# Transformer block with local and dilated attention, gated embedding and squared-ReLU feed-forward

A Trainium2 kernel in Tile, and a series of changes to it. Each change is traced through the code, then its result is given.

The kernel projects queries, keys and values, runs eight windowed heads with a sink and eight dilated heads, and then applies an output projection, a layer norm, a gated per-layer embedding, a squared-ReLU feed-forward and a second layer norm. Each fp32 operand of the main matrix products is split into a `hi` and a `lo` float32r tile, and three TensorE products are summed in PSUM. Half of the output projection, the gate and both feed-forward products go through `strassen`, a seven-product Winograd scheme over four k pieces, with PSUM chains "a", "b" and "c" and weights in the `wp` tags "r", "q", "k" and "g". Activation factors 1 to 7 sit in `s1h` to `s7l`, two slots per tag, and intermediate results pass through DRAM tiles such as `h_d`, `s_d` and `z_d`. Dependencies between tiles, DRAM tiles included, are tracked and turned into semaphore waits, and a tile whose tag has no free slot waits for an earlier tile's last reader.

## The inputs

The reference program's inputs, by name, type and shape:

~~~text
x: float32 [1, 512, 2048]
p: float32 [1, 1, 512, 256]
positions: int32 [1, 512]
w_in: float32 [1, 2048, 4608]
sink_a: float32 [1, 8]
gn_a: float32 [1, 1024]
gn_b: float32 [1, 1024]
w_o: float32 [1, 2048, 2048]
ln1_g: float32 [1, 2048]
ln1_b: float32 [1, 2048]
w1: float32 [1, 2048, 8192]
w2: float32 [1, 8192, 2048]
w_ple: float32 [1, 256, 2048]
w_ple_gate: float32 [1, 2048, 2048]
ln2_g: float32 [1, 2048]
ln2_b: float32 [1, 2048]
~~~

## The kernel

This version passes the check below.

~~~python
import math
from contextlib import ExitStack
import numpy as np
import concourse.bass as bass
import concourse.tile as tile
from concourse import mybir
from concourse.masks import make_identity
from concourse._compat import with_exitstack
F32 = mybir.dt.float32
R32 = mybir.dt.float32r
I32 = mybir.dt.int32
AF = mybir.ActivationFunctionType
ALU = mybir.AluOpType
P = 128
S = 512
D = 2048
NT = D // P
HD = 128
NQ = S // P
FF = 8192
FC = 1024
NFC = FF // FC
PLE = 256
ALPHA = 2.0 ** 0.25
LN_EPS = 1e-5
RMS_EPS = 1e-6
NEG = -1e30
SCALE = HD ** -0.5
THETA = 500000.0
PAT = ((128, 1), (512, 4), (2048, 16))
WIN = 128
@with_exitstack
def block_kernel(ctx: ExitStack, tc: tile.TileContext, xT, xn, pT, positions, w_in, w_o, w_gate, w_ple,
                 w1, w2, vecs, lnb, sink, mask_a, mask_b, rot, out):
    nc = tc.nc
    const = ctx.enter_context(tc.tile_pool(name="const", bufs=1))
    st = ctx.enter_context(tc.tile_pool(name="st", bufs=4))
    dr = ctx.enter_context(tc.tile_pool(name="dr", bufs=1, space=bass.MemoryType.DRAM))
    wp = ctx.enter_context(tc.tile_pool(name="wp", bufs=1))
    xpc = tc.tile_pool(name="xp", bufs=1)
    xp = xpc.__enter__()
    p1 = tc.tile_pool(name="p1", bufs=1, side="right")
    ph1 = p1.__enter__()
    pool = {"x": (xp, 32), "q": (ph1, 12), "ss": (ph1, 2)}
    pus = tc.tile_pool(name="pu", bufs=4, space=bass.MemoryType.PSUM)
    pss = tc.tile_pool(name="ps", bufs=4, space=bass.MemoryType.PSUM, side="right")
    ps = {"u": pus.__enter__(), "s": pss.__enter__()}
    def t_f(name, tag, dt=F32, rows=P):
        pl, n = pool[tag]
        return pl.tile([rows, S], dt, name=name, tag=tag, bufs=n)
    def w_tile(name, tag, shape=(P, 1024), dt=F32):
        return wp.tile(list(shape), dt, name=name, tag=tag, bufs=WB[tag])
    def pair(name, tag="c"):
        return w_tile(name, tag, (P, 2, S))
    def block(name, tag="g"):
        return w_tile(name, tag, (P, 4, HS))
    def bank(name="u", bufs=4):
        return ps[name].tile([P, S], F32, name=name, tag=name, bufs=bufs)
    def split(src, name, tag):
        hi = t_f(name + "h", tag, R32)
        lo = t_f(name + "l", tag, R32)
        nc.scalar.activation(hi, src, AF.Copy)
        nc.vector.tensor_tensor(lo, src, hi.bitcast(F32), op=ALU.subtract)
        return hi, lo
    def w_load(src, tag):
        t = w_tile("w" + tag, tag)[:, :src.shape[1]]
        (nc.gpsimd if tag == "k" else nc.sync).dma_start(t, src)
        return t
    def w_split(t):
        n = t.shape[1]
        hi = w_tile("wh", "wh", dt=R32)[:, :n]
        lo = w_tile("wl", "wl", dt=R32)[:, :n]
        nc.scalar.activation(hi, t, AF.Copy)
        nc.vector.tensor_tensor(lo, t, hi.bitcast(F32), op=ALU.subtract)
        return hi, lo
    def mm3(o, w, a, start, stop):
        wh, wl = w
        ah, al = a
        nc.tensor.matmul(o, wh, ah, start=start, stop=False)
        nc.tensor.matmul(o, wh, al, start=False, stop=False)
        nc.tensor.matmul(o, wl, ah, start=False, stop=stop)
    def piece_mm(o, raw, acts, k0):
        wh, wl = w_split(raw)
        for j in range(raw.shape[1] // P):
            k = k0 + j
            c = slice(j * P, (j + 1) * P)
            mm3(o, (wh[:, c], wl[:, c]), acts[k], k == 0, k == NT - 1)
    def unit(src, acts, mid=None):
        o = bank()
        for g in range(2):
            piece_mm(o, w_load(src[:, g * 1024:(g + 1) * 1024], "r"), acts, 8 * g)
            if g == 0 and mid:
                mid()
        return o
    def group(srcs, acts, n, then):
        os = [bank() for _ in srcs]
        for g in range(0, NT, 4 * n):
            for u, (o, src) in enumerate(zip(os, srcs)):
                raw = w_load(src[:, g * P:(g + 4 * n) * P], "r")
                then(g, u)
                piece_mm(o, raw, acts, g)
        return os
    y_d = dr.tile([NT, P, S], F32, name="y_d")
    h_d = dr.tile([2, 4, P, 4, HS], F32, name="h_d")
    ple_d = dr.tile([2, 4, P, 2, S], F32, name="ple_d")
    z_d = dr.tile([2, 4, P, 2, S], F32, name="z_d")
    s_d = dr.tile([NFC, 7, P, 4, HS], F32, name="s_d")
    ident = const.tile([P, P], F32, name="ident")
    make_identity(nc, ident)
    ones = const.tile([P, 1], F32, name="ones")
    nc.vector.memset(ones, 1.0)
    vec = const.tile([P, 3, NT], F32, name="vec")
    nsink = const.tile([P, 8], F32, name="nsink")
    snk = const.tile([P, 8], F32, name="snk")
    ma = w_tile("ma", "q")[:, :640]
    mb = w_tile("mb", "q")[:, :896]
    x_hl = [None] * NT
    x_at = {(0, 0): range(4), (0, 1): (4,), (0, 2): (5,), (0, 3): (6, 7)}
    x_at.update({(4, u): (8 + 2 * u, 9 + 2 * u) for u in range(4)})
    def load_x(g, u):
        for k in x_at.get((g, u), ()):
            r = t_f("xr", "q")
            nc.sync.dma_start(r, xT[k])
            x_hl[k] = split(r, "x", "x")
    os0 = group([w_in[u] for u in range(4)], x_hl, 1, load_x)
    nc.gpsimd.dma_start(vec, vecs)
    nc.gpsimd.dma_start(snk, bass.AP(tensor=sink.tensor, offset=sink.offset, ap=[[0, P], [1, 8]]))
    nc.sync.dma_start(ma, mask_a)
    nc.sync.dma_start(mb, mask_b)
    nc.vector.tensor_scalar(nsink, snk, -1.0, None, op0=ALU.mult)
    cosr = ph1.tile([32, S], F32, name="cosr")
    sinr = ph1.tile([32, S], F32, name="sinr")
    rc = const.tile([32, 2], F32, name="rc")
    nc.gpsimd.dma_start(rc, rot)
    pi = t_f("pi", "q", I32, 32)
    nc.gpsimd.dma_start(pi, bass.AP(tensor=positions.tensor, offset=positions.offset, ap=[[0, 32], [1, S]]))
    ang = t_f("ang", "q", F32, 32)
    nc.vector.tensor_copy(ang, pi)
    nc.vector.tensor_scalar(ang, ang, rc[:, 0:1], None, op0=ALU.mult)
    qi = t_f("qi", "q", I32, 32)
    qf = t_f("qf", "q", F32, 32)
    nc.vector.tensor_scalar(qi, ang, 1.0 / (2 * math.pi), None, op0=ALU.mult)
    nc.vector.tensor_copy(qf, qi)
    for c in PI2:
        nc.vector.scalar_tensor_tensor(ang, qf, -c, ang, op0=ALU.mult, op1=ALU.add)
    for lim, op in ((math.pi, ALU.is_gt), (-math.pi, ALU.is_lt)):
        nc.vector.tensor_scalar(qf, ang, lim, None, op0=op)
        for c in PI2:
            s = -c if lim > 0 else c
            nc.vector.scalar_tensor_tensor(ang, qf, s, ang, op0=ALU.mult, op1=ALU.add)
    nc.vector.tensor_scalar(ang, ang, PI_LO, -PI_LO, op0=ALU.min, op1=ALU.max)
    nc.scalar.activation(sinr, ang, AF.Sin)
    nc.vector.tensor_scalar(qf, ang, -1.0, None, op0=ALU.mult)
    nc.vector.tensor_tensor(qf, qf, ang, op=ALU.max)
    nc.vector.tensor_scalar(qf, qf, -1.0, math.pi / 2, op0=ALU.mult, op1=ALU.add)
    nc.scalar.activation(cosr, qf, AF.Sin)
    nc.vector.tensor_scalar(sinr, sinr, rc[:, 1:2], None, op0=ALU.mult)
    swap = [(i + 16) % 32 for i in range(32)]
    def rope_split(o):
        raw = t_f("qr", "q")
        nc.scalar.activation(raw, o, AF.Copy)
        sw = t_f("sw", "q", F32, 32)
        nc.vector.stream_shuffle(sw, raw[:32], swap)
        nc.vector.tensor_tensor(sw, sw, sinr, op=ALU.mult)
        nc.vector.tensor_tensor(raw[:32], raw[:32], cosr, op=ALU.mult)
        nc.vector.tensor_tensor(raw[:32], raw[:32], sw, op=ALU.add)
        return split(raw, "q", "q")
    def v_copy(o):
        raw = t_f("vr", "q")
        nc.scalar.activation(raw, o, AF.Copy)
        return raw
    def v_split(raw):
        pt = bank("s")
        for i in range(NQ):
            nc.tensor.transpose(pt[:, i * P:(i + 1) * P], raw[:, i * P:(i + 1) * P], ident)
        return split(pt, "v", "q")
    SPAN = {True: [(0, NQ)] * NQ, False: [(0, 2), (0, 3), (1, 3), (2, 2)]}
    KEYS = {True: [(b, 0, NQ) for b in range(NQ)],
            False: [(0, 0, 2), (3, 2, 4), (1, 0, 3), (2, 1, 4)]}
    class Head:
        def __init__(self, h, wide):
            self.h, self.wide = h, wide
            self.mask = mb if wide else ma
        def scores(self, q, k):
            wide = self.wide
            mx = st.tile([P, NQ], F32, name="mx")
            self.e = []
            for i, (k0, nk) in enumerate(SPAN[wide]):
                o = bank("s")[:, :nk * P]
                qs = slice(i * P, (i + 1) * P)
                kr = slice(k0 * P, (k0 + nk) * P)
                mm3(o, (q[0][:, qs], q[1][:, qs]), (k[0][:, kr], k[1][:, kr]), True, True)
                if i % 2 == 0:
                    es = pair("e")
                e = es[:, i % 2, :nk * P]
                off = (384 if wide else 256) + (k0 - i) * P
                nc.vector.tensor_tensor_reduce(e, o, self.mask[:, off:off + nk * P], 1.0, -3e38,
                                               op0=ALU.add, op1=ALU.max, accum_out=mx[:, i:i + 1])
                self.e.append(e)
            nm = st.tile([P, NQ], F32, name="nm")
            if wide:
                nc.vector.tensor_scalar(nm, mx, -SCALE, None, op0=ALU.mult)
            else:
                h = self.h
                nc.vector.tensor_scalar(nm, mx, -SCALE, nsink[:, h:h + 1], op0=ALU.mult, op1=ALU.min)
                sk = st.tile([P, NQ], F32, name="sk")
                nc.scalar.activation(sk, nm, AF.Exp, bias=snk[:, h:h + 1])
            den = st.tile([P, NQ], F32, name="den")
            rd = st.tile([P, NQ], F32, name="rd")
            for i, e in enumerate(self.e):
                nc.scalar.activation(e, e, AF.Exp, bias=nm[:, i:i + 1], scale=SCALE, accum_out=den[:, i:i + 1])
            if not wide:
                nc.vector.tensor_tensor(den, den, sk, op=ALU.add)
            nc.vector.reciprocal(rd, den)
            for i, e in enumerate(self.e):
                nc.vector.tensor_scalar(e, e, rd[:, i:i + 1], None, op0=ALU.mult)
        def turn(self):
            self.p = ph, pl = ph1.tile([P, NQ, S], R32, name="ph"), ph1.tile([P, NQ, S], R32, name="pl")
            for i, (k0, nk) in enumerate(SPAN[self.wide]):
                pt = bank("s").rearrange("p (a b) -> p a b", b=P)[:, :nk]
                for j in range(nk):
                    nc.tensor.transpose(pt[:, j], self.e[i][:, j * P:(j + 1) * P], ident)
                c = slice(i * P, (i + 1) * P)
                nc.scalar.activation(ph[:, k0:k0 + nk, c], pt, AF.Copy)
                nc.vector.tensor_tensor(pl[:, k0:k0 + nk, c], pt, ph[:, k0:k0 + nk, c].bitcast(F32),
                                        op=ALU.subtract)
        def values(self, v, ss, os):
            ph, pl = self.p
            o = bank("s")
            keys = KEYS[self.wide]
            for n, (b, q0, q1) in enumerate(keys):
                c = slice(q0 * P, q1 * P)
                r = slice(b * P, (b + 1) * P)
                mm3(o[:, c], (v[0][:, r], v[1][:, r]), (ph[:, b, c], pl[:, b, c]), n == 0, n == NQ - 1)
            if self.h % 2 == 0:
                os.append(pair("o", "k" if self.wide else "g"))
            ot = os[-1][:, self.h % 2]
            nc.scalar.activation(ot, o, AF.Copy)
            if ss is None:
                ss = t_f("ss", "ss")
                nc.scalar.activation(ss, o, AF.Square)
            else:
                sq = t_f("sq", "q")
                nc.scalar.activation(sq, o, AF.Square)
                nc.vector.tensor_tensor(ss, ss, sq, op=ALU.add)
            return ss
    def col_sums(o, src, i0):
        for i in range(NQ):
            nc.tensor.matmul(o[:, i0 + i:i0 + i + 1], src[:, i * P:(i + 1) * P], ones,
                             start=True, stop=True)
    def rsqrt(r, v):
        n = list(v.shape)
        a = st.tile(n, I32, name="ra")
        nc.vector.tensor_scalar(a, v.bitcast(I32), 1, None, op0=ALU.arith_shift_right)
        nc.vector.tensor_scalar(r.bitcast(I32), a, -1.0, float(0x5F3759DF), op0=ALU.mult, op1=ALU.add)
        t = st.tile(n, F32, name="rt")
        for _ in range(3):
            nc.vector.tensor_tensor(t, r, r, op=ALU.mult)
            nc.vector.scalar_tensor_tensor(t, t, -0.5, v, op0=ALU.mult, op1=ALU.mult)
            nc.vector.scalar_tensor_tensor(r, t, 1.5, r, op0=ALU.add, op1=ALU.mult)
    def spread(o, cols):
        for i in range(NQ):
            nc.tensor.matmul(o[:, i * P:(i + 1) * P], cols[:, i:i + 1].to_broadcast([P, P]), ident,
                             start=True, stop=True)
    def rms_stats(ss):
        so = bank("s")
        col_sums(so, ss, 0)
        v = st.tile([P, NQ], F32, name="v")
        nc.vector.tensor_scalar(v, so[:, :NQ], 1.0 / 1024, RMS_EPS, op0=ALU.mult, op1=ALU.add)
        r = st.tile([P, NQ], F32, name="r")
        rsqrt(r, v)
        return r
    def rms_scale(os, r, g0):
        ro = bank("s")
        spread(ro, r)
        rb = t_f("rb", "ss")
        nc.scalar.activation(rb, ro, AF.Copy)
        for j, o in enumerate(os):
            for i in range(2):
                g = g0 + 2 * j + i
                nc.vector.scalar_tensor_tensor(o[:, i], o[:, i], vec[:, 0, g:g + 1], rb, op0=ALU.mult, op1=ALU.mult)
            k = g0 + 2 * j
            nc.sync.dma_start(y_d[k:k + 2].rearrange("k p s -> p k s"), o)
    oA, oB = [], []
    ssA = ssB = None
    kA = [rope_split(os0[0]), rope_split(os0[2])]
    rA = [v_copy(os0[1]), v_copy(os0[3])]
    vA = []
    H, Q = [], []
    def early(h):
        if h == 0:
            vA.extend(v_split(r) for r in rA)
        if h >= 2:
            H[h - 2].turn()
        if 1 <= h <= 8:
            H.append(Head(h - 1, False))
            H[-1].scores(Q[h - 1], kA[(h - 1) // 4])
    def late(h):
        nonlocal ssA
        ssA = H[h].values(vA[h // 4], ssA, oA)
    for h in range(8):
        o = unit(w_in[4 + h], x_hl, lambda: early(h))
        Q.append(rope_split(o))
        if h >= 2:
            late(h - 2)
    V = None
    for h in range(8):
        w = w_in[12 + 3 * h:15 + 3 * h]
        hd = Head(h, True)
        def k_mid():
            nonlocal V
            if h == 0:
                early(8)
            else:
                V = v_split(V)
        def q_mid():
            nonlocal rA
            if h == 0:
                early(9)
            if h == 1:
                rA = rms_stats(ssA)
        k = rope_split(unit(w[0], x_hl, k_mid))
        if h == 0:
            late(6)
        else:
            last.turn()
        q = rope_split(unit(w[1], x_hl, q_mid))
        if h == 0:
            late(7)
        else:
            ssB = last.values(V, ssB, oB)
        o = unit(w[2], x_hl, (lambda: hd.scores(q, k)) if h < 7 else None)
        V = v_copy(o)
        last = hd
        if h == 1:
            rms_scale(oA, rA, 0)
    xpc.__exit__(None, None, None)
    sac = tc.tile_pool(name="sa", bufs=2)
    sa = sac.__enter__()
    hd.scores(q, k)
    g_d = dr.tile([2, 4, P, 2, S], F32, name="g_d")
    def embed(g, p, bank, pair_of):
        wh, wl = w_split(w_load(w_ple[g], "r"))
        for th in range(2):
            e = pair_of(th)
            for i in range(2):
                o = bank()
                t = 2 * th + i
                c = slice(t * P, (t + 1) * P)
                for k in range(2):
                    d = slice(k * S, (k + 1) * S)
                    mm3(o, (p[k][0][:, c], p[k][1][:, c]), (wh[:, d], wl[:, d]), k == 0, k == 1)
                nc.scalar.activation(e[:, i], o, AF.Copy)
            nc.scalar.dma_start(ple_d[th, g], e)
    p_hl = []
    for k in range(2):
        r = t_f("pr", "q")
        nc.sync.dma_start(r, pT[k])
        p_hl.append(split(r, "p", "q"))
    def s_tile(name, tag, shape=(P, 4, HS), dt=F32):
        pl = sa if tag[1] in "1567" else sb
        return pl.tile(list(shape), dt, name=name, tag=tag, bufs=2)
    def put(sg, p, src, key=None):
        hi, lo = (s_tile(f"s{p}{c}", f"s{p}{c}", dt=R32) for c in "hl")
        nc.scalar.activation(hi, src, AF.Copy)
        nc.vector.tensor_tensor(lo, src, hi.bitcast(F32), op=ALU.subtract)
        sg[key or p] = hi, lo
    sy = [{}, {}]
    def y_block(g, i, tag="g"):
        x = block("qh", tag)
        k0 = 8 * (i % 2) + 4 * g
        c = slice((i // 2) * HS, (i // 2 + 1) * HS)
        nc.sync.dma_start(x, y_d[k0:k0 + 4, :, c].rearrange("k p t -> p k t"))
        return x
    def plain(nh, kh, o, steps=range(4)):
        for k in steps:
            wh, wl = w_split(w_load(w_o[0, 2 * kh + nh, k], "r"))
            for j in range(2):
                i = 2 * (k % 2) + j
                c = slice(j * S, (j + 1) * S)
                for t in range(NQ):
                    ah, al = sy[k // 2][((1, 2), (21, 4))[t // 2][kh]]
                    x = slice((t % 2) * P, (t % 2 + 1) * P)
                    first, end = k == j == 0, j == 1 and k == 3
                    nc.tensor.matmul(o[t], ah[:, i, x], wh[:, c], start=first, stop=False)
                    nc.tensor.matmul(o[t], al[:, i, x], wh[:, c], start=False, stop=False)
                    nc.tensor.matmul(o[t], ah[:, i, x], wl[:, c], start=False, stop=end)
    zs = {}
    def x_load(th, n, z):
        nc.scalar.dma_start(z, xn[th * HS:(th + 1) * HS, n * S:(n + 1) * S].rearrange("(t p) s -> p t s", p=P))
    def plain_out(nh, kh, o):
        for th in range(2):
            if kh == 0:
                zs[th, nh] = pair("xt", "g")
                x_load(th, nh, zs[th, nh])
            z = zs[th, nh]
            for i in range(2):
                if kh == 0:
                    nc.vector.scalar_tensor_tensor(z[:, i], z[:, i], ALPHA, o[2 * th + i], op0=ALU.mult, op1=ALU.add)
                else:
                    nc.vector.tensor_tensor(z[:, i], z[:, i], o[2 * th + i], op=ALU.add)
            if kh:
                take_stats(th, nh, z)
    bs = [st.tile([P, 4, nc.vector.BN_STATS_DIM], F32, name=f"bs{t}", bufs=1) for t in range(NQ)]
    def take_stats(th, n, z):
        for i in range(2):
            nc.vector.bn_stats(bs[2 * th + i][:, n], z[:, i])
    def row_stats(th):
        mv = st.tile([P, 2, nc.vector.BN_AGGR_DIM], F32, name="mv")
        for i in range(2):
            nc.vector.bn_aggr(mv[:, i], bs[2 * th + i])
        v = st.tile([P, 2], F32, name="v2")
        nc.vector.tensor_scalar(v, mv[:, :, 1], LN_EPS, None, op0=ALU.add)
        r = st.tile([P, 2], F32, name="r2")
        rsqrt(r, v)
        return mv, r
    for g in range(2):
        put(sy[g], 1, y_block(g, 0, "c"))
        put(sy[g], 7, y_block(g, 2, "c"), 21)
    embed(0, p_hl, bank, lambda th: pair("pe", "g"))
    V = v_split(V)
    embed(1, p_hl, bank, lambda th: pair("pe", "g"))
    hd.turn()
    o = [bank() for _ in range(NQ)]
    plain(0, 0, o, range(1))
    ssB = hd.values(V, ssB, oB)
    plain(0, 0, o, range(1, 2))
    rB = rms_stats(ssB)
    plain(0, 0, o, range(2, 4))
    plain_out(0, 0, o)
    rms_scale(oB, rB, 8)
    o = [bank() for _ in range(NQ)]
    plain(1, 0, o)
    plain_out(1, 0, o)
    p1.__exit__(None, None, None)
    pss.__exit__(None, None, None)
    sbc = tc.tile_pool(name="sb", bufs=2, side="right")
    sb = sbc.__enter__()
    ps["c"] = ps["pt"] = ctx.enter_context(tc.tile_pool(name="pc", bufs=1, space=bass.MemoryType.PSUM, side="right"))
    for g in range(2):
        put(sy[g], 2, y_block(g, 1, "c"))
        put(sy[g], 4, y_block(g, 3, "c"))
    def y_sums(g):
        x = y_block(g, 3, "c")
        y = y_block(g, 2, "c")
        nc.vector.tensor_tensor(x, x, y, op=ALU.add)
        put(sy[g], 5, x)
        z = y_block(g, 0, "c")
        nc.vector.tensor_tensor(x, x, z, op=ALU.subtract)
        put(sy[g], 6, x)
        nc.vector.tensor_tensor(y, z, y, op=ALU.subtract)
        put(sy[g], 7, y)
        y = y_block(g, 1, "c")
        nc.vector.tensor_tensor(y, y, x, op=ALU.subtract)
        put(sy[g], 3, y)
    o = [bank() for _ in range(NQ)]
    plain(0, 1, o, range(2))
    y_sums(0)
    plain(0, 1, o, range(2, 4))
    y_sums(1)
    plain_out(0, 1, o)
    pus.__exit__(None, None, None)
    ps["a"] = ps["b"] = ctx.enter_context(tc.tile_pool(name="pa", bufs=1, space=bass.MemoryType.PSUM))
    def chain(c):
        return ps[c].tile([P, 2, S], F32, name=c, tag=c, bufs=1)
    def pt_bank(shape=(P, S)):
        return ps["pt"].tile(list(shape), F32, name="pt", tag="pt", bufs=2)
    o = chain("c")
    o = [o[:, 0], o[:, 1], pt_bank(), pt_bank()]
    plain(1, 1, o)
    plain_out(1, 1, o)
    def factors(g, sg):
        q = {}
        def get(*ks):
            for i in ks:
                q[i] = block("qh")
                nc.sync.dma_start(q[i], h_d[g, i])
        def b2():
            get(0, 2)
            nc.vector.tensor_tensor(q[2], q[0], q[2], op=ALU.subtract)
            put(sg, 7, q[2])
        def b3():
            get(1, 3)
            nc.vector.tensor_tensor(q[1], q[1], q[3], op=ALU.subtract)
            nc.vector.tensor_tensor(q[1], q[1], q[2], op=ALU.add)
            put(sg, 3, q[1])
        return [b2, b3, lambda: put(sg, 4, q[3])]
    def f_factors(m, sg):
        at = {False: {}, True: {}}
        for p in range(1, 8):
            for g in range(2):
                def step(p=p, g=g):
                    x = block("qs", "q")
                    nc.sync.dma_start(x, s_d[2 * m + g, p - 1])
                    put(sg[g], p, x)
                late = p in LATE
                at[late].setdefault(LATE[p][g] if late else STEPS.index((p, 2 * g + 1)) + 2, []).append(step)
        return at
    def strassen(src, sg, read, hold=False, between={}, steps=None):
        bank = {c: chain(c) for c in "abc"}
        b11, b12, b21, b22, t1, t2, t3, t4 = ({} for _ in range(8))
        def get(b, k, q, tag):
            if k not in b:
                b[k] = w_load(src(k, q), tag)
            return b[k]
        def sum4(k):
            if k not in t4:
                t4[k] = t2[k]
                nc.vector.tensor_tensor(t4[k], get(b21, k, 2, "r"), t2[k], op=ALU.subtract)
            return t4[k]
        def sum3(k, b):
            x = b12[k] if hold else w_load(src(k, 1), "q")
            nc.vector.tensor_tensor(x, b, x, op=ALU.subtract)
            t3[k] = x
            return x
        def factor(p, k):
            if p == 1:
                return get(b11, k, 0, "r")
            if p == 5:
                spent = k in b11
                x, y = get(b11, k, 0, "r"), get(b12, k, 1, "g" if hold else "q")
                get(t2, k, 3, "k")
                t1[k] = x if spent else y
                nc.vector.tensor_tensor(t1[k], y, x, op=ALU.subtract)
                nc.vector.tensor_tensor(t2[k], t2[k], t1[k], op=ALU.subtract)
                return t1[k]
            if p == 6:
                return t2[k]
            if p == 3:
                x = w_load(src(k, 3), "r")
                if k not in t3:
                    sum3(k, x)
                return x
            if p == 7:
                return t3[k] if k in t3 else sum3(k, w_load(src(k, 3), "r"))
            if p == 2:
                return get(b21, k, 2, "r")
            return sum4(k)
        for n, (p, k) in enumerate(steps or STEPS):
            for w in list(after):
                w[0] -= 1
                if w[0] == 0:
                    after.remove(w)
                    w[1]()
            for f in between.get(n, ()):
                f()
            ch, first = CHAIN[p]
            wh, wl = w_split(factor(p, k))
            if p == 6 and k in b21:
                sum4(k)
            sh, sl = sg[k // 2][p]
            skip = not first
            for j in range(2):
                i = 2 * (k % 2) + j
                c = slice(j * S, (j + 1) * S)
                for t in range(2):
                    x = slice(t * P, (t + 1) * P)
                    o = bank[ch][:, t]
                    nc.tensor.matmul(o, sh[:, i, x], wh[:, c], start=first and k == 0 and j == 0, stop=False,
                                     skip_group_check=skip)
                    nc.tensor.matmul(o, sl[:, i, x], wh[:, c], start=False, stop=False, skip_group_check=skip)
                    nc.tensor.matmul(o, sh[:, i, x], wl[:, c], start=False, stop=k == 3 and j == 1,
                                     skip_group_check=skip)
            if k == 3:
                read(p, bank[ch])
    after = []
    def quarters(done, tags={}, wait=2):
        c = {}
        def read(p, b):
            q = READ[p]
            if p in (1, 5, 6, 4):
                c[q] = pair(f"c{q[0]}{q[1]}", tags.get(q, "c"))
                nc.scalar.activation(c[q], b, AF.Copy)
            else:
                nc.vector.tensor_tensor(c[q], c[q], b, op=ALU.add)
            if p in LAST and wait:
                after.append([wait, lambda: done(*q, c[q])])
            elif p in LAST:
                done(*q, c[q])
        return read
    sh = [{}, {}]
    ha = {}
    def turned(th, n):
        z, g = zs[th, n], n % 2
        nc.gpsimd.dma_start(z_d[th, n], z)
        i = 2 * th + n // 2
        ha[g, i] = x = s_tile("ha", {0: "s4h", 1: "s4l", 2: "s7h", 3: "s7l"}[i])
        for b0 in (0, 2):
            pt = pt_bank((P, 2, HS))
            for b in range(2):
                for t in range(2):
                    nc.tensor.transpose(pt[:, b, t * P:(t + 1) * P], z[:, t, (b0 + b) * P:(b0 + b + 1) * P], ident)
            for b in range(2):
                j = 4 * n + b0 + b
                nc.scalar.activation(x[:, b0 + b], pt[:, b], AF.Identity, bias=vec[:, 2, j:j + 1],
                                     scale=vec[:, 1, j:j + 1])
        nc.gpsimd.dma_start(h_d[g, i], x)
    def norm_rows(th):
        mv, r = row_stats(th)
        for n in (0, 2, 1, 3):
            for i in range(2):
                z = zs[th, n][:, i]
                nc.vector.tensor_scalar(z, z, mv[:, i, 0:1], r[:, i:i + 1], op0=ALU.subtract, op1=ALU.mult)
            turned(th, n)
            g = n % 2
            if th == 1 and n >= 2:
                x = ha[g, 2]
                nc.vector.tensor_tensor(x, x, ha[g, 3], op=ALU.add)
                put(sh[g], 5, x)
            if th == 0 and n < 2:
                put(sh[g], 1, ha[g, 0])
                x = ha[g, 2]
                nc.vector.tensor_tensor(x, x, ha[g, 0], op=ALU.subtract)
                put(sh[g], 6, x)
            if th == 0 and n >= 2:
                put(sh[g], 2, ha[g, 1])
    def mixed(th, nh, y):
        n = 2 + nh
        z = s_tile("xt", "s1h", (P, 2, S))
        x_load(th, n, z)
        zs[th, n] = y
        nc.vector.scalar_tensor_tensor(y, z, ALPHA, y, op0=ALU.mult, op1=ALU.add)
        take_stats(th, n, y)
        if (th, 5 - n) in zs:
            norm_rows(th)
            if th == 1:
                ph, pl = (s_tile(f"p{c}", "s1l", (P, 2, S), R32) for c in "hl")
                r = s_tile("pr", "s1h", (P, 2, S))
                nc.sync.dma_start(r, pT.rearrange("k p s -> p k s"))
                nc.scalar.activation(ph, r, AF.Copy)
                nc.vector.tensor_tensor(pl, r, ph.bitcast(F32), op=ALU.subtract)
                rest.append([(ph[:, k], pl[:, k]) for k in range(2)])
    rest = []
    strassen(lambda k, q: w_o[1, q, k], sy, quarters(mixed, {(1, 0): "k"}, 0), steps=ENDS)
    for g in range(2, 4):
        embed(g, rest[0], pt_bank, lambda th: pair("pe", "g"))
    steps = [factors(g, sh[g]) for g in range(2)]
    mid = {3 + 2 * n: [f] for n, f in enumerate(steps[0] + steps[1])}
    for c in range(2):
        def gated(th, nh, g, c=c):
            nc.scalar.activation(g, g, AF.Sigmoid)
            nc.scalar.dma_start(g_d[th, 2 * c + nh], g)
        strassen(lambda k, q, c=c: w_gate[c, q, k], sh, quarters(gated), between=mid if c == 0 else {},
                 steps=FIRST5 if c == 0 else None)
    def residual(th, n):
        t = {}
        def load():
            for name, d in (("zn", z_d), ("sg", g_d), ("pl", ple_d)):
                t[name] = pair(name, "g")
                nc.sync.dma_start(t[name], d[th, n])
            t["gb"] = pair("gb", "g")
            nc.sync.dma_start(t["gb"], bass.AP(tensor=lnb.tensor, offset=lnb.offset + n * S,
                                               ap=[[0, P], [D, 2], [1, S]]))
        def scaled():
            nc.vector.tensor_tensor(t["sg"], t["sg"], t["pl"], op=ALU.mult)
            for i in range(2):
                z = t["zn"][:, i]
                nc.vector.scalar_tensor_tensor(z, z, ALPHA, t["gb"][:, 0], op0=ALU.mult, op1=ALU.mult)
        def summed():
            for i in range(2):
                z = t["zn"][:, i]
                nc.vector.scalar_tensor_tensor(z, t["gb"][:, 1], ALPHA, z, op0=ALU.mult, op1=ALU.add)
            nc.vector.tensor_tensor(t["zn"], t["zn"], t["sg"], op=ALU.add)
            nc.gpsimd.dma_start(z_d[th, n], t["zn"])
        return load, scaled, summed
    sf = [{}, {}]
    at = f_factors(0, sf)
    for n in range(NFC):
        f = {}
        mid = dict(at[False]) if n == NFC - 1 else {}
        for i, step in zip((6, 10, 13), residual(n % 2, n // 2)):
            mid[i] = mid.get(i, []) + [step]
        def squared(th, nh, x, n=n, f=f):
            f[th, nh] = y = block("f")
            for i in range(2):
                pt = pt_bank((P, 4, P))
                for b in range(4):
                    nc.tensor.transpose(pt[:, b], x[:, i, b * P:(b + 1) * P], ident)
                nc.scalar.activation(y[:, :, i * P:(i + 1) * P], pt, AF.Relu)
            nc.scalar.activation(y, y, AF.Square)
            def keep(p, t, eng=nc.gpsimd):
                eng.dma_start(s_d[n, p - 1], t)
            if (th, nh) != (1, 0):
                keep({(0, 0): 1, (0, 1): 2, (1, 1): 4}[th, nh], y, nc.scalar)
            else:
                nc.vector.tensor_tensor(f[1, 1], f[1, 0], f[1, 1], op=ALU.add)
                keep(5, f[1, 1])
            if (th, nh) == (0, 0):
                nc.vector.tensor_tensor(f[1, 0], f[0, 0], f[1, 0], op=ALU.subtract)
                keep(7, f[1, 0])
                nc.vector.tensor_tensor(f[1, 1], f[1, 1], f[0, 0], op=ALU.subtract)
                keep(6, f[1, 1])
                nc.vector.tensor_tensor(f[0, 1], f[0, 1], f[1, 1], op=ALU.subtract)
                keep(3, f[0, 1])
        strassen(lambda k, q, n=n: w1[n, q, k], sh, quarters(squared), between=mid)
    gb = []
    def last_sum(c):
        z, ends = {}, []
        for q in ((0, 0), (1, 1), (0, 1), (1, 0)):
            z[q] = x = pair("zl", "q" if q == (1, 0) else "c")
            nc.sync.dma_start(x, z_d[q[0], 2 * c + q[1]])
        def read(p, b):
            q = READ[p]
            nc.vector.tensor_tensor(z[q], z[q], b, op=ALU.add)
            if p in LAST:
                for t in range(2):
                    nc.vector.bn_stats(bs[2 * q[0] + t][:, 2 * c + q[1]], z[q][:, t])
                if c == 0:
                    nc.gpsimd.dma_start(z_d[q[0], q[1]], z[q])
            if p in LAST:
                ends.append(q[0])
                if c == 1 and ends.count(q[0]) == 2:
                    finish(q[0], z)
            if c == 1 and p == 5:
                for n in range(2):
                    gb.append([])
                    for i in range(2):
                        x = s_tile("gb", ("s5h", "s5l")[i], (P, 1024))
                        off = lnb.offset + (2 + i) * D + n * 1024
                        nc.gpsimd.dma_start(x, bass.AP(tensor=lnb.tensor, offset=off, ap=[[0, P], [1, 1024]]))
                        gb[n].append(x)
        return read
    def finish(th, z):
        mv, r = row_stats(th)
        for i in range(2):
            t = 2 * th + i
            x = s_tile("zf", ("s1h", "s1l")[th], (P, 2, S))
            nc.sync.dma_start(x, z_d[th, 0:2, :, i].rearrange("n p s -> p n s"))
            rows = slice(t * P, (t + 1) * P)
            for y, n, k in ((x.rearrange("p n s -> p (n s)"), 0, 2), (z[th, 0][:, i], 2, 1), (z[th, 1][:, i], 3, 1)):
                c = slice(n * S, (n + k) * S)
                g, b = gb[n // 2]
                o = slice((n % 2) * S, (n % 2 + k) * S)
                nc.vector.scalar_tensor_tensor(y, y, mv[:, i, 0:1], g[:, o], op0=ALU.subtract, op1=ALU.mult)
                nc.vector.scalar_tensor_tensor(y, y, r[:, i:i + 1], b[:, o], op0=ALU.mult, op1=ALU.add)
                nc.sync.dma_start(out[rows, c], y)
    NM = NFC // 2
    for m in range(NM):
        more = m < NM - 1
        late = at[True]
        if more:
            nsf = [{}, {}]
            at = f_factors(m + 1, nsf)
        for c in range(2):
            def read(p, b, c=c):
                e = pair("ev")
                nc.scalar.activation(e, b, AF.Copy)
                nc.gpsimd.dma_start(z_d[READ[p][0], 2 * c + READ[p][1]], e, accum_op=ALU.add)
            mid = late if c == 0 else at[False] if more else {}
            strassen(lambda k, q, m=m, c=c: w2[m, c, q, k], sf, read if more else last_sum(c), m + c > 0, mid,
                     STEPS if more or c == 0 else ENDS)
        if more:
            sf = nsf
    sac.__exit__(None, None, None)
    sbc.__exit__(None, None, None)
HS = S // 2
WB = {"r": 4, "q": 2, "k": 4, "wh": 3, "wl": 3, "c": 3, "g": 4}
STEPS = ((1, 0), (1, 1), (5, 0), (1, 2), (5, 1), (1, 3), (5, 2), (6, 0), (5, 3), (6, 1), (6, 2), (6, 3),
         (3, 0), (7, 0), (3, 1), (7, 1), (3, 2), (7, 2), (3, 3), (7, 3),
         (2, 0), (4, 0), (4, 1), (2, 1), (4, 2), (4, 3), (2, 2), (2, 3))
LATE = {2: (12, 16), 4: (14, 18)}
TAIL = STEPS[12:]
FIRST1 = ((1, 0), (1, 1), (1, 2), (1, 3), (5, 0), (5, 1), (5, 2), (6, 0), (5, 3), (6, 1), (6, 2), (6, 3)) + TAIL
FIRST5 = ((5, 0), (5, 1), (5, 2), (5, 3), (1, 0), (1, 1), (1, 2), (1, 3), (2, 0), (6, 0), (6, 1), (6, 2), (6, 3),
          (3, 0), (7, 0), (3, 1), (7, 1), (3, 2), (7, 2), (3, 3), (7, 3),
          (2, 1), (4, 0), (4, 1), (4, 2), (2, 2), (4, 3), (2, 3))
ENDS = STEPS[:12] + ((2, 0), (7, 0), (7, 1), (7, 2), (7, 3), (2, 1), (4, 0), (4, 1), (4, 2), (4, 3),
                     (3, 0), (2, 2), (3, 1), (3, 2), (2, 3), (3, 3))
CHAIN = {1: ("a", True), 6: ("a", False), 7: ("a", False), 4: ("a", False), 5: ("b", True), 3: ("b", False),
         2: ("c", True)}
READ = {1: (0, 0), 2: (0, 0), 6: (0, 1), 3: (0, 1), 5: (1, 1), 7: (1, 1), 4: (1, 0)}
LAST = (2, 3, 7, 4)
PI2 = []
_r = 2 * math.pi
for _b in (4, 12, 20):
    _c = math.floor(_r * 2.0 ** _b) / 2.0 ** _b if _b < 20 else float(np.float32(_r))
    PI2.append(_c)
    _r -= _c
PI_LO = float(np.nextafter(np.float32(math.pi), np.float32(0)))
def _units(w, kt):
    n = w.shape[1] // P
    return np.ascontiguousarray(w.reshape(kt, P, n, P).transpose(2, 1, 0, 3)).reshape(n, P, kt * P)
def _quarters(w, rows):
    n = w.shape[1] // 1024
    t = w.reshape(-1, P, n, 2, S)
    t = np.stack([t[r] for r in rows])
    t = t.reshape(2, -1, 2, P, n, 2, S).transpose(4, 0, 5, 1, 3, 2, 6)
    return np.ascontiguousarray(t).reshape(n, 4, -1, P, 1024)
def _constants():
    p = np.arange(P)[:, None]
    d = np.arange(640)[None, :] - 256 - p
    ma = np.where(np.abs(d) <= WIN, 0.0, NEG).astype(np.float32)
    d = np.arange(896)[None, :] - 384 - p
    n = sum(((d % r == 0) & (np.abs(d) <= w // 2)).astype(np.int64) for w, r in PAT)
    mb = np.where(n > 0, np.log(np.maximum(n, 1)) / SCALE, NEG).astype(np.float32)
    f = (THETA ** (-np.arange(0, 32, 2, dtype=np.float64) / 32)).astype(np.float32)
    rot = np.stack([np.concatenate([f, f]), np.repeat(np.float32([-1, 1]), 16)], axis=1)
    return ma, mb, np.ascontiguousarray(rot)
def kernel(x, p, positions, w_in, sink_a, gn_a, gn_b, w_o, ln1_g, ln1_b, w1, w2, w_ple, w_ple_gate,
           ln2_g, ln2_b):
    import concourse.bacc as _bacc
    from concourse.bass_utils import run_bass_kernel_spmd as _run
    a = {k: np.asarray(v) for k, v in locals().items() if not k.startswith("_")}
    cols = [1024, 1280, 1152, 1408] + [128 * h for h in range(8)]
    for h in range(8):
        cols += [2560 + 128 * h, 1536 + 128 * h, 3584 + 128 * h]
    wi = _units(a["w_in"][0], 16)[np.array(cols) // P]
    wple = a["w_ple"][0].reshape(2, P, 4, S).transpose(2, 1, 0, 3)
    halves = [np.arange(8), np.arange(8, 16)]
    w2 = []
    for m in range(NFC // 2):
        rows = [np.concatenate([16 * m + 8 * g + 4 * kh + np.arange(4) for g in range(2)]) for kh in range(2)]
        w2.append(_quarters(a["w2"][0], rows))
    gn = np.concatenate([a["gn_a"][0], a["gn_b"][0]])
    vecs = np.stack([v.reshape(NT, P).T for v in
                     (gn, a["ln1_g"][0], a["ln1_b"][0])], axis=1)
    ma, mb, rot = _constants()
    arrays = {
        "xT": a["x"][0].T.reshape(NT, P, S),
        "xn": a["x"][0],
        "pT": a["p"][0, 0].T.reshape(2, P, S),
        "positions": a["positions"],
        "w_in": wi,
        "w_o": _quarters(a["w_o"][0], halves),
        "w_gate": _quarters(a["w_ple_gate"][0], halves),
        "w_ple": wple.reshape(4, P, 1024),
        "w1": _quarters(a["w1"][0], halves),
        "w2": np.stack(w2),
        "vecs": vecs,
        "lnb": np.stack([a[k][0] for k in ("ln1_g", "ln1_b", "ln2_g", "ln2_b")]),
        "sink": a["sink_a"],
        "mask_a": ma,
        "mask_b": mb,
        "rot": rot,
    }
    arrays = {f"in_{k}": np.ascontiguousarray(v) for k, v in arrays.items()}
    nc = _bacc.Bacc("TRN2", target_bir_lowering=False, num_devices=1)
    args = [nc.dram_tensor(k, v.shape, mybir.dt.from_np(v.dtype), kind="ExternalInput").ap()
            for k, v in arrays.items()]
    out = nc.dram_tensor("out_0", (S, D), F32, kind="ExternalOutput").ap()
    with tile.TileContext(nc) as tc:
        block_kernel(tc, *args, out)
    r = _run(nc, [arrays], core_ids=[0])
    got = r.results[0]["out_0"]
    return np.ascontiguousarray(got).reshape(1, S, D)
~~~

## The check

Each version is built for the chip and then run in the instruction-level simulator with its race detector on. The run must end, and the outputs must be finite and agree with the reference within bounds. A version can fail by a data race (a PSUM bank conflict among them), a semaphore race, a deadlock, NaN or inf, wrong values, a read of memory that it has not written, or a refusal by the build. The simulator fills memory that was never written with NaN and refuses most reads of bytes that still belong to an earlier tile. Tile gives a tile its slot at its first write; tiles of one tag take their slots in the order in which the code first writes them, while other ready work may be reordered; a deadlock over slots is found when the kernel is built.

## Change 1, to the kernel above

~~~diff
--- before.py
+++ after.py
@@ -609,7 +609,7 @@
                 put(sh[g], 5, x)
             if th == 0 and n < 2:
                 put(sh[g], 1, ha[g, 0])
-                x = ha[g, 2]
+                x = ha[g, 3]
                 nc.vector.tensor_tensor(x, x, ha[g, 0], op=ALU.subtract)
                 put(sh[g], 6, x)
             if th == 0 and n >= 2:
@@ -625,7 +625,7 @@
             norm_rows(th)
             if th == 1:
                 ph, pl = (s_tile(f"p{c}", "s1l", (P, 2, S), R32) for c in "hl")
-                r = s_tile("pr", "s1h", (P, 2, S))
+                r = pair("pr", "q")
                 nc.sync.dma_start(r, pT.rearrange("k p s -> p k s"))
                 nc.scalar.activation(ph, r, AF.Copy)
                 nc.vector.tensor_tensor(pl, r, ph.bitcast(F32), op=ALU.subtract)
~~~

In `norm_rows`, the block from which `ha[g, 0]` is subtracted before `put(sh[g], 6, x)` becomes `ha[g, 3]`, and `mixed` loads `pr` into tag `q`. Two things are to be checked: whether `ha[g, 3]` holds, at that subtraction, the sum that factor 6 needs, and whether tag `q` yields a slot for `pr` at that point of the `w_o` `strassen` call.

In the `ENDS` order, `norm_rows(1)` runs after step (4, 3) and `norm_rows(0)` after (3, 3). For `n >= 2` the first still executes `x = ha[g, 2]` and `nc.vector.tensor_tensor(x, x, ha[g, 3], op=ALU.add)`. The sum h21 + h22 therefore lies in `ha[g, 2]`, while `ha[g, 3]` is only read and keeps h22. `norm_rows(0)` now subtracts `ha[g, 0]` from `ha[g, 3]`, so `put(sh[g], 6, x)` receives h22 - h11. The Winograd factor is h21 + h22 - h11, and h21 is missing.

Tag `q` has two slots. With `hold` False its last users in this call are the four `sum3` tiles, each last read by the `w_split` of (7, k). Step (7, 3) is number 16 and `pr` comes after number 21, so `pr` gets a slot.

The `sh` factors feed both `w_gate` calls and all eight `w1` calls. `CHAIN` adds product 6 to bank "a", and products 7 and 4 accumulate on top, so quarters (0, 1), (1, 1) and (1, 0) all come out wrong, though finite.

Verdict: it gives wrong values.

Result: the version gave wrong values.

~~~text
output 0 (1, 512, 2048): relative error 8.398e-01 (under 2e-2 is asked for); farthest at (0, 259, 1188): -18.93973731994629 for 21.911401748657227
~~~

## Change 2, to the kernel above

~~~diff
--- before.py
+++ after.py
@@ -338,7 +338,6 @@
     sac = tc.tile_pool(name="sa", bufs=2)
     sa = sac.__enter__()
     hd.scores(q, k)
-    g_d = dr.tile([2, 4, P, 2, S], F32, name="g_d")
     def embed(g, p, bank, pair_of):
         wh, wl = w_split(w_load(w_ple[g], "r"))
         for th in range(2):
@@ -490,11 +489,12 @@
         for p in range(1, 8):
             for g in range(2):
                 def step(p=p, g=g):
-                    x = block("qs", "q")
+                    x = block("qs", "q" if m else "g")
                     nc.sync.dma_start(x, s_d[2 * m + g, p - 1])
                     put(sg[g], p, x)
-                late = p in LATE
-                at[late].setdefault(LATE[p][g] if late else STEPS.index((p, 2 * g + 1)) + 2, []).append(step)
+                plan = LATE if m or g == 0 else {**LATE, 3: (3, 4), 7: (3, 6)}
+                late = p in plan
+                at[late].setdefault(plan[p][g] if late else STEPS.index((p, 2 * g + 1)) + 2, []).append(step)
         return at
     def strassen(src, sg, read, hold=False, between={}, steps=None):
         bank = {c: chain(c) for c in "abc"}
@@ -582,7 +582,6 @@
     ha = {}
     def turned(th, n):
         z, g = zs[th, n], n % 2
-        nc.gpsimd.dma_start(z_d[th, n], z)
         i = 2 * th + n // 2
         ha[g, i] = x = s_tile("ha", {0: "s4h", 1: "s4l", 2: "s7h", 3: "s7l"}[i])
         for b0 in (0, 2):
@@ -638,38 +637,25 @@
     mid = {3 + 2 * n: [f] for n, f in enumerate(steps[0] + steps[1])}
     for c in range(2):
         def gated(th, nh, g, c=c):
+            n = 2 * c + nh
+            e = pair("pl", "g")
+            nc.scalar.dma_start(e, ple_d[th, n])
+            hk = block("hk")
+            nc.scalar.dma_start(hk, h_d[n % 2, 2 * th + n // 2])
             nc.scalar.activation(g, g, AF.Sigmoid)
-            nc.scalar.dma_start(g_d[th, 2 * c + nh], g)
+            nc.vector.tensor_tensor(g, g, e, op=ALU.mult)
+            for i in range(2):
+                pt = pt_bank()
+                for b in range(4):
+                    nc.tensor.transpose(pt[:, b * P:(b + 1) * P], hk[:, b, i * P:(i + 1) * P], ident)
+                nc.vector.scalar_tensor_tensor(g[:, i], pt, ALPHA, g[:, i], op0=ALU.mult, op1=ALU.add)
+            nc.scalar.dma_start(z_d[th, n], g)
         strassen(lambda k, q, c=c: w_gate[c, q, k], sh, quarters(gated), between=mid if c == 0 else {},
                  steps=FIRST5 if c == 0 else None)
-    def residual(th, n):
-        t = {}
-        def load():
-            for name, d in (("zn", z_d), ("sg", g_d), ("pl", ple_d)):
-                t[name] = pair(name, "g")
-                nc.sync.dma_start(t[name], d[th, n])
-            t["gb"] = pair("gb", "g")
-            nc.sync.dma_start(t["gb"], bass.AP(tensor=lnb.tensor, offset=lnb.offset + n * S,
-                                               ap=[[0, P], [D, 2], [1, S]]))
-        def scaled():
-            nc.vector.tensor_tensor(t["sg"], t["sg"], t["pl"], op=ALU.mult)
-            for i in range(2):
-                z = t["zn"][:, i]
-                nc.vector.scalar_tensor_tensor(z, z, ALPHA, t["gb"][:, 0], op0=ALU.mult, op1=ALU.mult)
-        def summed():
-            for i in range(2):
-                z = t["zn"][:, i]
-                nc.vector.scalar_tensor_tensor(z, t["gb"][:, 1], ALPHA, z, op0=ALU.mult, op1=ALU.add)
-            nc.vector.tensor_tensor(t["zn"], t["zn"], t["sg"], op=ALU.add)
-            nc.gpsimd.dma_start(z_d[th, n], t["zn"])
-        return load, scaled, summed
     sf = [{}, {}]
     at = f_factors(0, sf)
     for n in range(NFC):
         f = {}
-        mid = dict(at[False]) if n == NFC - 1 else {}
-        for i, step in zip((6, 10, 13), residual(n % 2, n // 2)):
-            mid[i] = mid.get(i, []) + [step]
         def squared(th, nh, x, n=n, f=f):
             f[th, nh] = y = block("f")
             for i in range(2):
@@ -692,7 +678,7 @@
                 keep(6, f[1, 1])
                 nc.vector.tensor_tensor(f[0, 1], f[0, 1], f[1, 1], op=ALU.subtract)
                 keep(3, f[0, 1])
-        strassen(lambda k, q, n=n: w1[n, q, k], sh, quarters(squared), between=mid)
+        strassen(lambda k, q, n=n: w1[n, q, k], sh, quarters(squared), between=at[False] if n == NFC - 1 else {})
     gb = []
     def last_sum(c):
         z, ends = {}, []
@@ -747,7 +733,7 @@
                 nc.scalar.activation(e, b, AF.Copy)
                 nc.gpsimd.dma_start(z_d[READ[p][0], 2 * c + READ[p][1]], e, accum_op=ALU.add)
             mid = late if c == 0 else at[False] if more else {}
-            strassen(lambda k, q, m=m, c=c: w2[m, c, q, k], sf, read if more else last_sum(c), m + c > 0, mid,
+            strassen(lambda k, q, m=m, c=c: w2[m, c, q, k], sf, read if more else last_sum(c), True, mid,
                      STEPS if more or c == 0 else ENDS)
         if more:
             sf = nsf
~~~

The residual is now formed in `gated` from `h_d` and `ple_d` and stored to `z_d`, and the first `f_factors` loads move to tag `g` on a new schedule. Two things are to be checked: whether `z_d[th, n]` holds the complete residual in row layout before any accumulating DMA reaches it, and whether tag `g` frees slots for `qs` beside the held `b12` tiles.

`gated` sets `n = 2 * c + nh`, multiplies the sigmoid by `ple_d[th, n]` and loads `h_d[n % 2, 2 * th + n // 2]`. That is the block `turned(th, n)` stored with gain and bias applied. Four transposes per `i` turn it into rows, and ALPHA times `pt` is added. Two `c` by four quarters write all eight `z_d` blocks; the last runs at step 1 of the first `w1` call. Accumulation starts only in `w2`, and as `z_d` is a tracked tile it waits for the store's completion, as the DMA page of the Trainium skill demands. The residual is complete.

Tag `g` has four slots. In the last `w1` call `b12` uses `q`, and eight `qs` tiles at steps 3 to 17 are each freed by `put`. In the first `w2` call the `f` tiles drain by themselves. Then come `b12[0]`, `qs`, `b12[1]`, `qs`, `b12[2]`, `b12[3]`, where `put` frees both `qs`. The `qs` of steps 12 to 18 follow `b12[0]`, last read at (7, 0), step 13. Factors 2 and 4 are first used at steps 20 and 21, so no wait closes a circle.

Verdict: it passes the check.

Result: the version passed the check.

## Change 3, to the kernel above

~~~diff
--- before.py
+++ after.py
@@ -633,7 +633,7 @@
     rest = []
     strassen(lambda k, q: w_o[1, q, k], sy, quarters(mixed, {(1, 0): "k"}, 0), steps=ENDS)
     for g in range(2, 4):
-        embed(g, rest[0], pt_bank, lambda th: pair("pe", "g"))
+        embed(g, rest[0], pt_bank, lambda th: s_tile("pe", ("s6h", "s6l")[th], (P, 2, S)))
     steps = [factors(g, sh[g]) for g in range(2)]
     mid = {3 + 2 * n: [f] for n, f in enumerate(steps[0] + steps[1])}
     for c in range(2):
~~~

The `pe` tiles of the last two `embed` calls move from tag `g` to tags `s6h` and `s6l`. Two things are to be checked: whether slots of `s6h` and `s6l` come free for `pe` without waiting on work that itself needs `embed` to finish, and whether each `pe` tile stays intact until its store to `ple_d` has read it.

Tags `s6h` and `s6l` have two slots each. After the `w_o` call's last use of `sy` factor 6, the next writers in code order are the two `put(sh[g], 6, x)` calls in `norm_rows(0)`. They precede the `pe` tiles, and they fill both slots. These `sh` tiles are read by every (6, k) step up to the last `w1` call.

The first `embed` fills the two `pt` banks, and its Copy into `pe` waits for `s6h`. With both banks occupied, the other six banks of the two `embed` calls cannot start, so their matmuls still owe reads of `ph` and `pl`. Those two tiles occupy both `s1l` slots, so the `lo` half of `put(sh[0], 1, ha[0, 0])` waits. The gate call can run its (5, k) steps, but (1, 0) multiplies by that `lo` tile. The (6, k) steps accumulate on bank "a" after factor 1, so they never run and `s6h` is never released. The circle is closed.

The second place would hold: the store to `ple_d` is a tracked reader, so a `pe` slot is not handed on before it.

Verdict: it deadlocks.

Result: the version deadlocked.

~~~text
DeadlockException: Deadlock detected!
Tile wk_6496 (needed by I-6497, InstDMACopy from kernel.py::67) is waiting for a slot of tag 'k' of pool 'wp' (bufs=4); all of that tag's slots are held by wk_5882, wk_5906, wk_5930, wk_5963.
Tile s1l_5709 (needed by I-5711, InstTensorTensor from kernel.py::366) is waiting for a slot of tag 's1l' (without tag= or offset=, a tile's tag is its name) of pool 'sa' (bufs=2); all of that tag's slots are held by ph_5548, pl_5549.
Tile wq_6249 (needed by I-6250, InstDMACopy from kernel.py::67) is waiting for a slot of tag 'q' of pool 'wp' (bufs=2); all of that tag's slots are held by wq_6175, wq_6212.
Tile pe_5797 (needed by I-5805, InstActivation from kernel.py::353) is waiting for a slot of tag 's6h' of pool 'sa' (bufs=2); all of that tag's slots are held by s6h_5713, s6h_5764.
[cut]
~~~

## Change 4, on top of change 2

~~~diff
--- before.py
+++ after.py
@@ -338,8 +338,8 @@
     sac = tc.tile_pool(name="sa", bufs=2)
     sa = sac.__enter__()
     hd.scores(q, k)
-    def embed(g, p, bank, pair_of):
-        wh, wl = w_split(w_load(w_ple[g], "r"))
+    def embed(g, p, bank, pair_of, raw=None):
+        wh, wl = w_split(raw or w_load(w_ple[g], "r"))
         for th in range(2):
             e = pair_of(th)
             for i in range(2):
@@ -628,11 +628,16 @@
                 nc.sync.dma_start(r, pT.rearrange("k p s -> p k s"))
                 nc.scalar.activation(ph, r, AF.Copy)
                 nc.vector.tensor_tensor(pl, r, ph.bitcast(F32), op=ALU.subtract)
-                rest.append([(ph[:, k], pl[:, k]) for k in range(2)])
+                p = [(ph[:, k], pl[:, k]) for k in range(2)]
+                for g in range(2, 4):
+                    embed(g, p, pt_bank, lambda th: pair("pe", "g"), rest[g - 2])
     rest = []
-    strassen(lambda k, q: w_o[1, q, k], sy, quarters(mixed, {(1, 0): "k"}, 0), steps=ENDS)
-    for g in range(2, 4):
-        embed(g, rest[0], pt_bank, lambda th: pair("pe", "g"))
+    def rest_load():
+        for g in range(2, 4):
+            rest.append(s_tile("we", "s6l", (P, 1024)))
+            nc.sync.dma_start(rest[-1], w_ple[g])
+    strassen(lambda k, q: w_o[1, q, k], sy, quarters(mixed, {(1, 0): "k"}, 0),
+             between={16: [rest_load]}, steps=ENDS)
     steps = [factors(g, sh[g]) for g in range(2)]
     mid = {3 + 2 * n: [f] for n, f in enumerate(steps[0] + steps[1])}
     for c in range(2):
~~~

The last two `embed` calls move into `mixed`, with their `w_ple` weights loaded into `s6l` tiles by `rest_load` at step 16. Two things are to be checked: whether both `s6l` slots are done with `sy` factor 6 by then and released before `put(sh[g], 6, x)`, and whether tag `g` has slots for `pe` while `zs` tiles are live.

In `ENDS` the last reads of `sy[0][6]` and `sy[1][6]` are steps (6, 1) and (6, 3), numbers 9 and 11. `rest_load` runs before number 16, so both `s6l` slots can pass to the `we` tiles. The `embed` calls sit in `mixed(1, 0)`, after (4, 3) at number 21, and `w_split` is the only reader of `we`. `put(sh[g], 6, x)` follows in `norm_rows(0)`, after number 27. In code order the claims on `s6l` are `sy`, `we`, `sh`. The `embed` work needs `ph` and `pl` in `s1l`, free since factor 1's last step, and two `pt` banks; none of these waits on a later claim.

Tag `g` has four slots, filled by `zs[0, 0]`, `zs[1, 0]`, `zs[0, 1]` and `zs[1, 1]`. `norm_rows(1)` precedes `embed`, and the transposes in `turned` are the last readers of `zs[1, 0]` and `zs[1, 1]`. Two slots come free for four `pe` tiles. Each `pe` is filled by two Copies and read by one store to `ple_d`, so the third follows the first's store. `zs[0, 0]` and `zs[0, 1]` may stay until `norm_rows(0)`.

Verdict: it passes the check.

Result: the version passed the check.

## Change 5, on top of change 4

~~~diff
--- before.py
+++ after.py
@@ -582,6 +582,7 @@
     ha = {}
     def turned(th, n):
         z, g = zs[th, n], n % 2
+        nc.gpsimd.dma_start(z_d[th, n], z)
         i = 2 * th + n // 2
         ha[g, i] = x = s_tile("ha", {0: "s4h", 1: "s4l", 2: "s7h", 3: "s7l"}[i])
         for b0 in (0, 2):
@@ -603,12 +604,12 @@
             turned(th, n)
             g = n % 2
             if th == 1 and n >= 2:
-                x = ha[g, 2]
-                nc.vector.tensor_tensor(x, x, ha[g, 3], op=ALU.add)
+                x = ha[g, 3]
+                nc.vector.tensor_tensor(x, x, ha[g, 2], op=ALU.add)
                 put(sh[g], 5, x)
             if th == 0 and n < 2:
                 put(sh[g], 1, ha[g, 0])
-                x = ha[g, 2]
+                x = ha[g, 3]
                 nc.vector.tensor_tensor(x, x, ha[g, 0], op=ALU.subtract)
                 put(sh[g], 6, x)
             if th == 0 and n >= 2:
@@ -707,7 +708,7 @@
                     gb.append([])
                     for i in range(2):
                         x = s_tile("gb", ("s5h", "s5l")[i], (P, 1024))
-                        off = lnb.offset + (2 + i) * D + n * 1024
+                        off = lnb.offset + i * D + n * 1024
                         nc.gpsimd.dma_start(x, bass.AP(tensor=lnb.tensor, offset=off, ap=[[0, P], [1, 1024]]))
                         gb[n].append(x)
         return read
@@ -738,7 +739,7 @@
                 nc.scalar.activation(e, b, AF.Copy)
                 nc.gpsimd.dma_start(z_d[READ[p][0], 2 * c + READ[p][1]], e, accum_op=ALU.add)
             mid = late if c == 0 else at[False] if more else {}
-            strassen(lambda k, q, m=m, c=c: w2[m, c, q, k], sf, read if more else last_sum(c), True, mid,
+            strassen(lambda k, q, m=m, c=c: w2[m, c, q, k], sf, read if more else last_sum(c), m + c > 0, mid,
                      STEPS if more or c == 0 else ENDS)
         if more:
             sf = nsf
@@ -818,7 +819,7 @@
         "w1": _quarters(a["w1"][0], halves),
         "w2": np.stack(w2),
         "vecs": vecs,
-        "lnb": np.stack([a[k][0] for k in ("ln1_g", "ln1_b", "ln2_g", "ln2_b")]),
+        "lnb": np.stack([a["ln2_g"][0], a["ln2_b"][0]]),
         "sink": a["sink_a"],
         "mask_a": ma,
         "mask_b": mb,
~~~

The `z_d` store returns to `turned`, the running sum moves to `ha[g, 3]`, `lnb` shrinks to two rows, and `hold` is again `m + c > 0`. Two things are to be checked: whether `ha[g, 3]` holds the right sums at both `put` calls that read it, and whether tag `q` serves `b12` and `sum3` in the first `w2` `strassen` call.

`norm_rows(1)` adds `ha[g, 2]` into `ha[g, 3]` and hands it to `put(sh[g], 5, x)`, which is h21 + h22. The earlier store of `ha[g, 3]` to `h_d` is a tracked reader, so the add waits and `h_d[g, 3]` keeps h22. No line writes `ha[g, 3]` again before `norm_rows(0)` subtracts `ha[g, 0]`, so `put(sh[g], 6, x)` gets h21 + h22 - h11. Its two `s7l` slots are next claimed inside the gate call.

In the first `w2` call `m + c > 0` is False. `b12` enters `q` at steps 2, 4, 6 and 8; every `b11` was loaded earlier, so `t1` is the `r` tile and each `b12` is freed by one subtraction. `sum3` takes `q` at steps 12, 14, 16 and 18, and each tile is last read one step later. Two slots suffice, since `qs` uses `g` while `m` is 0.

The store in `turned` adds a reader to `zs[1, 0]` and `zs[1, 1]`, but it needs no slot that `embed` holds. The later `z_d` store in `gated` waits for it. `lnb` holds gain in row 0 and bias in row 1, as `i * D` reads them.

Verdict: it passes the check.

Result: the version passed the check.
